# A change to a kernel

A Trainium2 kernel in raw Bass. Each change is traced through the code before it is run; then its result is given, and at the end why.

## The inputs

From the reference program:

~~~python
D_MODEL = 1024
BATCH = 1
SEQ = 2048
DEPTH = 1
DEC_BATCH = 8
DEC_SEQ = 8
PAST_LEN = 16384
PAGE_SIZE = 128
MIX_WIDTH = D_MODEL
CONV_WIDTH = MIX_WIDTH // 2
CONV_GROUPS = 8
CONV_K = 3
M_WIDTH = MIX_WIDTH - CONV_WIDTH
M_HEADS = 4
HEAD_DIM = M_WIDTH // M_HEADS
N_META = 16
CHUNK = 128
EPS = 1e-6
PROJ_SPLITS = [CONV_WIDTH, CONV_WIDTH, CONV_WIDTH, CONV_WIDTH,
               M_WIDTH, M_WIDTH, M_WIDTH, M_WIDTH, M_WIDTH,
               M_HEADS, M_HEADS]
PROJ_WIDTH = sum(PROJ_SPLITS)
kernel_name = 'hymba_conv_mlstm_decode_step'
_drawn_inputs = setup_inputs
def setup_inputs(seed: int = 0) -> dict:
    key = jax.random.key(seed)
    ks = jax.random.split(key, 16)
    f32 = jnp.float32
    return {
        'x_prompt': jax.random.normal(ks[0], (BATCH, SEQ, D_MODEL), f32),
        'x_sample': jax.random.normal(ks[1], (DEC_BATCH, DEC_SEQ, D_MODEL), f32),
        'state_conv': jax.random.normal(ks[2], (DEC_BATCH, CONV_K - 1, CONV_WIDTH), f32),
        'state_mlstm_c': 0.5 * jax.random.normal(ks[3], (DEC_BATCH, M_HEADS, HEAD_DIM, HEAD_DIM), f32),
        'state_mlstm_n': 0.5 * jax.random.normal(ks[4], (DEC_BATCH, M_HEADS, HEAD_DIM), f32),
        'state_mlstm_m': jax.random.normal(ks[5], (DEC_BATCH, M_HEADS), f32),
        'meta_tokens': jax.random.normal(ks[6], (N_META, D_MODEL), f32),
        'norm_gain': 1.0 + 0.05 * jax.random.normal(ks[7], (D_MODEL,), f32),
        'w_in': jax.random.normal(ks[8], (D_MODEL, PROJ_WIDTH), f32) * D_MODEL ** -0.5,
        'conv_w': jax.random.normal(ks[9], (CONV_K, CONV_WIDTH), f32) * CONV_K ** -0.5,
        'b_igate': 0.1 * jax.random.normal(ks[10], (M_HEADS,), f32),
        'b_fgate': jnp.linspace(3.0, 6.0, M_HEADS, dtype=f32) + 0.1 * jax.random.normal(ks[11], (M_HEADS,), f32),
        'mh_norm_gain': 1.0 + 0.05 * jax.random.normal(ks[12], (M_WIDTH,), f32),
        'w_out': jax.random.normal(ks[13], (MIX_WIDTH, D_MODEL), f32) * MIX_WIDTH ** -0.5,
        'final_norm_gain': 1.0 + 0.05 * jax.random.normal(ks[14], (D_MODEL,), f32),
    }
def setup_inputs(seed=0):
    import zlib
    import numpy as np
    out = dict(_drawn_inputs(seed))
    spreads = {}
    factors = {'meta_tokens': 2.695, 'mh_norm_gain': 5.424}
    for name, (base, spread) in spreads.items():
        noise = np.random.default_rng([zlib.crc32(name.encode()), seed]).standard_normal(out[name].shape)
        drawn = base * np.exp(spread * noise) if base else spread * noise
        out[name] = __import__('jax').numpy.asarray(drawn.astype(out[name].dtype))
    for name, factor in factors.items():
        out[name] = (out[name] * factor).astype(out[name].dtype)
    return out
~~~

## The kernel

This version passes the check below. Parts that the changes do not touch are left out, as marked.

~~~python
import concourse.bass as bass
from concourse import mybir
from contextlib import ExitStack
F32 = mybir.dt.float32
F16 = mybir.dt.float16
BF16 = mybir.dt.bfloat16
ALU = mybir.AluOpType
ACT = mybir.ActivationFunctionType
P = 128
D = 1024
KT = D // P
SEQ = 2048
# ... lines 13 to 15 left out
H = 4
CW = 512
NB, CH = 4, 4
BT = CH * P
NTOK = MIX + SEQ
EPS = 1e-6
NEG = -1.0e30
WS = 64.0
SK = float(P) ** -0.5
K, V, Q, GC, HC, GB, ZC, O, ZM = range(9)
NT = 9
# ... lines 27 to 32 left out
STATES_OUT = STATES_IN + 3 * H
PARAMS = KT + 4 * H
STAGES = 3
# ... lines 36 to 42 left out
YOPS = 7
B_T1, B_T2, B_T3, B_T4, B_21, B_22, B_11 = range(7)
SLABS = 8
SLAB_FIRST = {(1, 1): 0, (1, 2): 2, (2, 1): 4, (2, 2): 6}
T0_PRO = 0
# ... lines 48 to 56 stand in the diff
    for t in range(NT):
        names += [("mix", t)] if b == 0 else []
        names += {V: [] if first and b == 0 else ["hT"], Q: ["kT"]}.get(t, [])
    return names
def t1_uses(b, first):
    names = []
    for t in range(NT):
        names += {K: ["mix cols"] if b == 0 else [], Q: ["cols"]}.get(t, []) if first else []
        names += {Q: ["args"], GC: ["kv"], HC: ["score"], GB: ["num"], O: ["hT"]}.get(t, []) if b == 0 else []
        names += [("state", t - V)] if b == 1 and t in (V, Q, GC) else []
        names += ["gates"] if first and t == GATES_AT[b] else []
        names += ["next cols"] if first and b == NB - 2 and t == ZM else []
# ... lines 69 to 86 left out
class Order:
    def __init__(self, eng, sem):
        self.eng, self.sem, self.n, self.last = eng, sem, 0, None
    def did(self, instruction):
        instruction.then_inc(self.sem, 1)
        self.n += 1
        self.last = (self.sem, self.n)
    def mark(self, instruction, sem, value):
        self.last = (sem, value)
    def settle(self):
        if self.last:
            self.eng.wait_ge(*self.last)
# ... lines 99 to 103 left out
def build(nc, x_prompt, x_sample, state_conv, state_c, state_n, state_m, meta, norm_gain, w_in, conv_w,
# ... lines 105 to 107 left out
    with ctx:
        ctx.enter_context(nc.allow_non_contiguous_dma(reason="small parameters and states"))
        def sb(name, shape, dt=F32):
            return ctx.enter_context(nc.sbuf_tensor(name, shape, dt))
        def sem(name):
            return ctx.enter_context(nc.semaphore(name))
        xTh, xTl = sb("xTh", [P, KT, NTOK], F16), sb("xTl", [P, KT, NTOK], F16)
        Wh, Wl = sb("Wh", [P, NT, KT, P], F16), sb("Wl", [P, NT, KT, P], F16)
        Wg = sb("Wg", [P, KT, P], F16)
        mparts = sb("mparts", [64 + H, NTOK], BF16)
# ... lines 118 to 121 left out
        wst = [sb(f"wst{i}", [P, KT, P]) for i in range(STAGES)]
        flat = [w[:, :, :].rearrange("p k c -> p (k c)") for w in wst]
        wgst = sb("wgst", [P, KT, 2 * H])
# ... lines 125 to 127 left out
        xtmp = [xmore[:, i * BT:(i + 1) * BT] for i in range(2)]
        fgain = sb("fgain", [P, D])
        ident, ones = sb("ident", [P, P]), sb("ones", [P, P])
        identb, maskb = sb("identb", [P, P], BF16), sb("maskb", [P, P], BF16)
# ... lines 132 to 137 stand in the diff
        npo = par[:, STATES_IN:STATES_IN + H]
        cpo = par[:, STATES_IN + H:STATES_OUT].rearrange("p (j h) -> p h j", h=H)
        gain, mhg = par[:, STATES_OUT:STATES_OUT + KT], par[:, STATES_OUT + KT:STATES_OUT + KT + H]
        cwt = par[:, STATES_OUT + KT + H:].rearrange("p (j h) -> p h j", h=H)
# ... lines 142 to 195 left out
        yops = [[w_pair(Wh, Q), w_pair(Wl, Q), w_pair(Wh, HC), w_pair(Wl, HC)],
                [w_pair(Wh, ZC), w_pair(Wl, ZC), flat[2].bitcast(F16)[:, 0:YOPS * 2 * P], cs16[:, 0:YOPS * 2 * P]]]
        bank = [ctx.enter_context(nc.psum_tensor(f"bank{i}", [P, BT], F32)) for i in range(8)]
        PB, T0, T1, A, S, N = bank[0:2], bank[2], bank[3], bank[4], bank[5], bank[6:8]
        T1_END = t1(H, 0, "args", False) - t1_uses(0, False).index("args")
        SMP = [T1, PB[0]]
        CHAINS = [(A, S, N[0]), (PB[0], PB[1], N[1])]
        par_in, states_in, bias_in, gate_in, fg_in, cs_in = (sem(n) for n in (
# ... lines 204 to 210 stand in the diff
        x_sq, x_ms, x_rs = sem("x_sq"), sem("x_ms"), sem("x_rs")
        x_high, x_low = sem("x_high"), sem("x_low")
        tile_done, p_free = sem("tile_done"), [sem("p0_free"), sem("p1_free")]
        t0_full, t0_free, t1_full, t1_free = sem("t0_full"), sem("t0_free"), sem("t1_full"), sem("t1_free")
        a_full, a_free, s_full, s_free = sem("a_full"), sem("a_free"), sem("s_full"), sem("s_free")
        e_full, e_ready, n_full, n_free = sem("e_full"), sem("e_ready"), sem("n_full"), sem("n_free")
        arg_ready, dp_ready = sem("arg_ready"), sem("dp_ready")
        g_logits, g_abs, g_exp, g_ln, rows_ready = (
            sem(n) for n in ("g_logits", "g_abs", "g_exp", "g_ln", "rows_ready"))
        sel_ready, q_scaled, gc_used = sem("sel_ready"), sem("q_scaled"), sem("gc_used")
        tanh_zc, tanh_zm, g_done = sem("tanh_zc"), sem("tanh_zm"), sem("g_done")
        rec_ready, h_sq, h_ms, h_rs = sem("rec_ready"), sem("h_sq"), sem("h_ms"), sem("h_rs")
        yc_ready, yc_high, yc_low, ym_high, ym_low = (
            sem(n) for n in ("yc_ready", "yc_high", "yc_low", "ym_high", "ym_low"))
        y_out_c, y_out_m = sem("y_out_c"), sem("y_out_m")
        mx_q, mx_tanh_zc, mx_tanh_zm, mx_gc_used, mx_g = (
            sem(n) for n in ("mx_q", "mx_tanh_zc", "mx_tanh_zm", "mx_gc_used", "mx_g"))
        mx_rec, mx_sq, mx_ms, mx_rs, mx_yc, mx_yc_high, mx_yc_low, mx_ym_high, mx_ym_low = (
            sem(n) for n in ("mx_rec", "mx_sq", "mx_ms", "mx_rs", "mx_yc", "mx_yc_high", "mx_yc_low",
                             "mx_ym_high", "mx_ym_low"))
        mx_out_c, mx_out_m, mx_v_wide, mx_n, mx_states, cs_out = (
            sem(n) for n in ("mx_out_c", "mx_out_m", "mx_v_wide", "mx_n", "mx_states", "cs_out"))
        cn_meta, cn_out, dve_step, act_step, pool_step, out_sem = (
            sem(n) for n in ("cn_meta", "cn_out", "dve_step", "act_step", "pool_step", "out_sem"))
        wo_sums, wo_high, wo_low, wo_out, wo_ops_in, finals, rows_out = (
            sem(n) for n in ("wo_sums", "wo_high", "wo_low", "wo_out", "wo_ops_in", "finals", "rows_out"))
        wo_in = [sem(f"wo_in{i}") for i in range(STAGES)]
        y_sums, y_sums_high, y_sums_low, y_out_s = (
            sem(n) for n in ("y_sums", "y_sums_high", "y_sums_low", "y_out_s"))
        y_in, r_in, b_store = ([sem(f"{n}{i}") for i in range(2)] for n in ("y_in", "r_in", "b_store"))
        smp_y_in, smp_r_in, smp_full, smp_added, smp_store = (
            sem(n) for n in ("smp_y_in", "smp_r_in", "smp_full", "smp_added", "smp_store"))
        prod_done, p1_copied, x_plus, s6_out, u7_out, c11_out, c12_out, c21_out, c22_out = (
            sem(n) for n in ("prod_done", "p1_copied", "x_plus", "s6_out", "u7_out", "c11_out", "c12_out", "c21_out", "c22_out"))
        b_sq, b_ms, b_rs, b_out, b_last = (sem(n) for n in ("b_sq", "b_ms", "b_rs", "b_out", "b_last"))
# ... lines 246 to 307 left out
        def _(sp):
# ... lines 309 to 383 left out
            sp.dma_start(fgain[:, :], final_gain.rearrange("(o d) -> o d", o=1).broadcast_to([P, D])).then_inc(fg_in, 16)
# ... lines 385 to 393 left out
            for third, ops in enumerate(((B_T1, B_T4), (B_T2, B_21), (B_T3, B_22))):
                sp.wait_ge(tile_done, NT * (NB * (H - 1) + third + 1))
# ... lines 396 to 401 left out
            sp.wait_ge(tile_done, NT * (NB * H - 1) + V + 1)
# ... lines 403 to 416 left out
            sp.wait_ge(tile_done, NT * (NB * H - 1) + GB + 1)
            load_y(0)
            sp.wait_ge(cs_out, 16 * H)
            sp.wait_ge(tile_done, NT * NB * H)
# ... lines 421 to 434 left out
        def _(pool):
            made = [0]
            def step(ins):
                ins.then_inc(pool_step, 1)
                made[0] += 1
                pool.wait_ge(pool_step, made[0])
            pool.memset(biasg[:, :], 0.0).then_inc(bias_clear, 1)
            pool.wait_ge(bias_clear, 1)
            step(pool.memset(ident[:, :], 0.0))
            step(pool.affine_select(out=ident[:, :], in_=ident[:, :], compare_op=ALU.not_equal, fill=1.0, base=0,
                                    pattern=[[-1, P]], channel_multiplier=1))
            step(pool.memset(halves[:, :], -0.5))
            pool.memset(Wg[:, :, :], 0.0).then_inc(const, 1)
            pool.wait_ge(const, 1)
            def x_power(unit):
                n = MIX if unit == 0 else P
                pool.wait_ge(x_sq, unit + 1)
# ... lines 452 to 467 stand in the diff
            step(pool.memset(mst[:, :], 0.0))
            step(pool.memset(rows[0:32, :], 0.0))
            step(pool.memset(rows[32:GR, :], 1.0))
            x_power(3)
            for tile, first_of, rest, start in ((restart, chunks(restart), 1.0, 0.0), (remix, samples(remix), 1.0, 0.0),
                                               (forget, forget[:, :].rearrange("p (b t) -> p b t", t=DS), 0.0, NEG)):
                step(pool.memset(tile[:, :], rest))
                step(pool.memset(first_of[:, :, 0], start))
# ... lines 476 to 483 stand in the diff
                                    pattern=[[1, P]], channel_multiplier=-1))
            step(pool.tensor_copy(mixmask[:, :], maskb[0:MIX, 0:MIX]))
            step(pool.memset(v1[:, :, P:DV1], 1.0))
            step(pool.memset(um[:, 0:2], 0.0))
            step(pool.memset(v1m[:, P:DV1], 1.0))
            step(pool.memset(rbm[:, :], 0.0))
            step(pool.memset(qm[:, :], 0.0))
            for at, n in SEGS[1:]:
                step(pool.affine_select(out=mixmask[:, at:at + n], in_=mixmask[:, at:at + n], compare_op=ALU.is_ge,
                                        fill=NEG, base=-at, pattern=[[0, n]], channel_multiplier=1))
            step(pool.memset(segind[:, :], 1.0))
            step(pool.affine_select(out=segind[:, :], in_=segind[:, :], compare_op=ALU.is_ge, fill=0.0, base=-META,
                                    pattern=[[-DS, DB]], channel_multiplier=1))
            pool.affine_select(out=segind[:, :], in_=segind[:, :], compare_op=ALU.is_ge, fill=0.0, base=META + DS - 1,
# ... lines 498 to 509 stand in the diff
                ops = y_ops[2 * b:2 * b + 2, bass.ds(g, 1), :, :].rearrange("r g p e -> p (r g) e")
                src = yst[:, part, :, :, :].rearrange("p (r m) s t -> p r (m s t)", r=2)
                if part:
                    pool.dma_start(ops[:, :, A12 * 2 * P:(A22 + 1) * 2 * P], src).then_inc(out, 16)
                else:
                    pool.dma_start(ops[:, :, 0:2 * P], src[:, :, 0:2 * P]).then_inc(out, 16)
            def y_operands(g, b):
                n = nth(g, b)
                for i, (op, x, y) in enumerate(((S1, y_quarter(yc[:, :], 1), y_quarter(dp[:, :], 1)),
# ... lines 519 to 521 left out
                    pool.tensor_tensor(ysum[:, :, op - S1, :], x, y, ALU.add if op == S1 else ALU.subtract).then_inc(y_sums, 1)
                    pool.wait_ge(y_sums, n * 4 + (i + 1))
            def store_sums(g, b):
                pool.wait_ge(y_sums_high, nth(g, b) + 1)
                parts = ysumst[:, :, :, :, :].rearrange("p r o s t -> p (r o) s t")
                pool.tensor_tensor(parts[:, :, 1, :], ysum[:, :, :, :].rearrange("p r o t -> p (r o) t"), parts[:, :, 0, :],
                                   ALU.subtract).then_inc(y_sums_low, 1)
# ... lines 529 to 531 left out
            def output_sums(slab):
                pool.wait_ge(wo_in[slab % STAGES], slab_loads(slab))
# ... lines 534 to 536 left out
                for op, x, y in ((B_T1, b12, b11), (B_T2, b22, sums[:, B_T1, :]), (B_T3, b22, b12), (B_T4, b21, sums[:, B_T2, :])):
                    pool.tensor_tensor(sums[:, op, :], x, y, ALU.subtract).then_inc(wo_sums, 1)
                    pool.wait_ge(wo_sums, 4 * slab + op + 1)
            def store_mixed(g, part):
                done, out = ((mx_yc_low, mx_out_c), (mx_ym_low, mx_out_m))[part]
# ... lines 542 to 565 stand in the diff
                if first and b == 0:
                    x_power(9)
                if b == 0:
                    store_mixed(g, 0)
                if b == 1:
                    pool.wait_ge(mx_states, g + 1)
                    dst = c_s[:, bass.ds(g, 1), :, :].rearrange("b h d v -> d (b h) v")
                    pool.dma_start(dst, cs[:, :, 0:P]).then_inc(cs_out, 16)
# ... lines 574 to 599 stand in the diff
                pool.wait_ge(r_in[n % 2], 32 * (n // 2 + 1))
                pool.wait_ge(p1_copied, n + 1)
                z1, z2 = Z[n % 2]
                for part in (z1[:, BT:D], z2[:, BT:D], z2[:, 0:BT]):
                    pool.tensor_tensor(part, part, p1s[n % 2], ALU.add).then_inc(x_plus, 1)
# ... lines 605 to 641 left out
        def _(pe):
            mm = nc.tensor.matmul
            def split_product(out, wh, wl, k0, k1, tok, n):
                for k in range(k0, k1):
# ... lines 646 to 648 left out
                    last = mm(out, wl[:, k, :], xh, start=False, stop=(k == KT - 1))
                return last
            def value_product(out, tok, n):
                for k in range(KT):
# ... lines 653 to 655 left out
                    last = mm(out, xl, Wh[:, V, k, :], start=False, stop=(k == KT - 1))
# ... lines 657 to 659 left out
            def use_t1(count):
                pe.wait_ge(t1_free, count)
            def gates(units, tok, n, count):
# ... lines 663 to 665 left out
                for k in range(KT):
                    mm(T1[:, 0:n], Wg[:, k, :], xTh[:, k, tok:tok + n], start=(k == 0), stop=False)
                    last = mm(T1[:, 0:n], Wg[:, k, :], xTl[:, k, tok:tok + n], start=False, stop=(k == KT - 1))
                last.then_inc(t1_full, 1)
            def columns(units, n, count):
# ... lines 671 to 677 left out
                mm(T1[:, 256:256 + DB * H], ones[0:H, :], drl[:, :], start=True, stop=True).then_inc(t1_full, 1)
            def transposed(src, count):
                use_t0(count)
                for c in range(CH):
                    last = nc.tensor.transpose(T0[:, c * P:(c + 1) * P], src[:, c * P:(c + 1) * P], ident[:, :])
                last.then_inc(t0_full, 1)
            def chunk(g, b, c, first):
# ... lines 685 to 698 left out
                last = mm(out, eh[:, c * P:(c + 1) * P], cn[:, :], start=False, stop=True)
# ... lines 700 to 722 left out
            def at_end(g, b, t, first):
# ... lines 724 to 736 left out
                if t == GC:
# ... lines 738 to 740 left out
                    for c in range(CH):
                        cc = slice(c * P, (c + 1) * P)
                        last = mm(S[:, cc], kf[:, cc], qf[:, cc], start=True, stop=True)
# ... lines 744 to 787 left out
            def pe_block(g, b, first):
                for t in range(NT):
# ... lines 790 to 800 left out
                    if t == V:
                        for c in range(CH):
                            if c == CH // 2:
                                at_half(g, b, t, first)
                            last = value_product(out[:, c * P:(c + 1) * P], tok0(b) + c * P, P)
                        last.then_inc(tile_done, 1)
                    elif first and b == 0 and t == K:
                        for c in range(CH):
# ... lines 809 to 814 left out
                            last = split_product(out[:, c * P:(c + 1) * P], Wh[:, t, :, :], Wl[:, t, :, :], 0, KT, tok0(b) + c * P, P)
# ... lines 816 to 838 left out
            for h in range(2):
# ... lines 840 to 842 left out
                for k, i, op in terms:
                    mm(SMP[h][:, :], ysmp[:, k, :], w_operand(xTh, i, op), start=(k == 0 and op == B_11), stop=False)
                    last = mm(SMP[h][:, :], ysmp[:, k, :], w_operand(xTl, i, op), start=False, stop=(k == KT - 1))
# ... lines 846 to 848 left out
            def product(n, bank_, y_op, w_op, start):
                for i in range(H):
# ... lines 851 to 855 left out
                    last = mm(bank_[:, :], yl, wh, start=False, stop=(i == H - 1), skip_group_check=not start)
# ... lines 857 to 867 left out
            for n in range(UNITS):
# ... lines 869 to 871 left out
                elif n == 1:
                    pe.wait_ge(p_free[1], H * NT * NB // 2)
# ... lines 874 to 893 left out
                if n == 0:
                    pe.wait_ge(finals, 1)
                    pe.wait_ge(smp_added, 1)
                    nc.tensor.transpose(T1[0:STATES_OUT, 0:P], par[:, 0:STATES_OUT], ident[:, :]).then_inc(t1_full, 1)
        @block.scalar
        def _(act):
            order = Order(act, act_step)
            did, mark, fn = order.did, order.mark, order.after(nc.scalar.activation)
            def x_square(unit):
                n, i = x_tokens(unit)[1], x_buffer(unit)
                act.wait_ge(x_in[i], 16 * x_loads(unit))
                mark(fn(junk[0:n, :], x_raw[i][0:n, :], ACT.Square, accum_out=ssx[0:n, unit:unit + 1]).then_inc(x_sq, 1), x_sq, unit + 1)
            def x_high_part(unit):
                n, i = x_tokens(unit)[1], x_buffer(unit)
                if unit >= X_EARLY + 2:
                    x_turned(act, unit - 2)
                elif unit >= X_EARLY:
                    act.wait_ge(x_low, 3)
                act.wait_ge(x_rs, unit + 1)
                mark(fn(x_high_rows(unit)[0:n, :], x_raw[i][0:n, :], ACT.Copy, scale=rsx[0:n, unit:unit + 1]).then_inc(x_high, 1), x_high, unit + 1)
            def gate_logits(unit, n, count):
# ... lines 915 to 917 left out
                mark(fn(gate_rows(unit, n)[0], T1[0:GR, 0:n], ACT.Identity, bias=biasg[:, :], scale=1.0 / WS).then_inc(g_logits, 1), g_logits, unit + 1)
            def gate_logs(unit, n):
                t = gate_rows(unit, n)[1]
                act.wait_ge(g_abs, unit + 1)
                mark(fn(t, t, ACT.Exp).then_inc(g_exp, 1), g_exp, unit + 1)
                mark(fn(t, t, ACT.Ln, bias=1.0).then_inc(g_ln, 1), g_ln, unit + 1)
            def columns_part(first_chunk, chunks_, n, count):
                act.wait_ge(t1_full, count + 1)
                src = T1[0:n, 0:64 * chunks_].rearrange("p (c k r) -> p c k r", k=2, r=32)[:, :, :, 0:H]
                for kind in range(2):
                    did(fn(cols[0:n, first_chunk:first_chunk + chunks_, kind, :], src[:, :, kind, :], ACT.Exp))
# ... lines 929 to 933 left out
                if first_chunk:
                    some = slice(first_chunk, first_chunk + chunks_)
                    a = T1[:, 0:64 * CH].rearrange("p (c r) -> p c r", r=64)[:, :, A_COL:A_COL + H]
                    did(fn(cols[:, some, 3, :], a, ACT.Copy))
# ... lines 938 to 945 stand in the diff
                count = t0(g, b, ("mix", t), first)
                src = T0[:, 0:MIX]
                if t in (HC, GB):
                    return
                act.wait_ge(t0_full, count + 1)
                if t == K:
                    mark(copy(kfm[:, :], src, SK / WS).then_inc(t0_free, 1), t0_free, count + 1)
                if t == V:
                    act.wait_ge(mx_v_wide, g)
                    mark(copy(v1m[:, 0:P], T0[0:MIX, 0:P], 1 / WS).then_inc(t0_free, 1), t0_free, count + 1)
                if t == Q:
                    act.wait_ge(mx_q, g)
                    mark(copy(qfm[:, :], src, 1 / WS).then_inc(t0_free, 1), t0_free, count + 1)
                if t == GC:
                    act.wait_ge(mx_gc_used, g)
                    mark(copy(gcm[:, :], src, 1 / WS).then_inc(t0_free, 1), t0_free, count + 1)
                if t == ZC:
                    act.wait_ge(mx_g, g)
                    mark(fn(tzm[:, :], src, ACT.Tanh, scale=0.5 / WS).then_inc(mx_tanh_zc, 1), mx_tanh_zc, g + 1)
                if t == O:
                    mark(fn(tom[:, :], src, ACT.Tanh, scale=0.5 / WS).then_inc(t0_free, 1), t0_free, count + 1)
                if t == ZM:
                    mark(fn(tzm[:, :], src, ACT.Tanh, scale=0.5 / WS).then_inc(mx_tanh_zm, 1), mx_tanh_zm, g + 1)
            def heads_high(g, b, count):
# ... lines 970 to 972 left out
                mark(fn(yst[:, 1, :, 0, :], chunks(dp[:, :]), ACT.Copy).then_inc(ym_high, 1), ym_high, n)
            def sums_high(g, b):
# ... lines 975 to 977 left out
                mark(fn(ysumst[:, :, :, 0, :].rearrange("p r o t -> p (r o) t"), ysum[:, :, :, :].rearrange("p r o t -> p (r o) t"),
                        ACT.Copy).then_inc(y_sums_high, 1), y_sums_high, n)
            def at_half(g, b, t, first):
# ... lines 981 to 984 left out
                if t == GC and b == 0:
                    act.wait_ge(t1_full, t1(g, b, "args", first) + 1)
                    did(fn(dpm[:, :], T1[0:MIX, 0:MIX], ACT.Exp))
                    mark(fn(ehm[:, :], T1[:, P:P + MIX], ACT.Exp).then_inc(t1_free, 1), t1_free, t1(g, b, "args", first) + 1)
# ... lines 989 to 999 left out
            def evacuate(g, b, t):
# ... lines 1001 to 1005 left out
                act.wait_ge(tile_done, n * NT + (t + 1))
                if t == K:
                    mark(copy(kf[:, :], src, SK / WS).then_inc(free, 1), free, left + 1)
                if t == V:
                    mark(copy(v1[:, :, 0:P], chunks(src), 1 / WS).then_inc(free, 1), free, left + 1)
                if t == Q:
                    act.wait_ge(q_scaled, n)
                    mark(copy(qf[:, :], src, 1 / WS).then_inc(free, 1), free, left + 1)
                if t == GC:
                    act.wait_ge(gc_used, n)
                    mark(copy(gcs[:, :], src, 1 / WS).then_inc(free, 1), free, left + 1)
                if t == ZC:
                    act.wait_ge(g_done, n)
                    mark(fn(tz[:, :], src, ACT.Tanh, scale=0.5 / WS).then_inc(tanh_zc, 1), tanh_zc, n + 1)
                if t == O:
                    mark(fn(to[:, :], src, ACT.Tanh, scale=0.5 / WS).then_inc(free, 1), free, left + 1)
                if t == ZM:
                    act.wait_ge(yc_ready, n + 1)
                    mark(fn(tz[:, :], src, ACT.Tanh, scale=0.5 / WS).then_inc(tanh_zm, 1), tanh_zm, n + 1)
            def at_end(g, b, t, first):
                n = nth(g, b)
                if t == Q:
# ... lines 1028 to 1034 left out
                    for out, src, kind, free, value in ((eh, A, 4, a_free, n * 3 + 1), (dp, dp, 3, dp_ready, n + 1 - NB)) if g else (
# ... lines 1036 to 1038 left out
                        for c in range(CH):
                            cc = slice(c * P, (c + 1) * P)
                            last = fn(out[:, cc], src[:, cc], ACT.Exp, bias=sel[:, c, kind:kind + 1])
# ... lines 1042 to 1044 left out
                if t == GB and b == 0:
                    act.wait_ge(mx_rec, g + 1)
                    mark(fn(junk[0:MIX, 0:P], T1[0:MIX, 0:P], ACT.Square, scale=hm[:, 1:2], accum_out=hm[:, 2:3]).then_inc(mx_sq, 1), mx_sq, g + 1)
                if t == ZC:
                    act.wait_ge(yc_ready, n + 1)
                    act.wait_ge(y_out_c, n * 16)
                    mark(fn(yst[:, 0, :, 0, :], chunks(yc[:, :]), ACT.Copy).then_inc(yc_high, 1), yc_high, n + 1)
                    if b == 0:
                        act.wait_ge(mx_yc, g + 1)
                        act.wait_ge(mx_out_c, g * 16)
                        mark(fn(ystm[:, 0, 0, :], ycm[:, :], ACT.Copy).then_inc(mx_yc_high, 1), mx_yc_high, g + 1)
                if t == O:
                    act.wait_ge(rec_ready, n + 1)
                    for c in range(CH):
                        last = fn(junk[:, 0:P], N[c // 2][:, (c % 2) * DV1:(c % 2) * DV1 + P], ACT.Square,
                                  scale=rec[:, c:c + 1], accum_out=hss[:, c:c + 1])
                        if c < CH - 1:
                            did(last)
                    mark(last.then_inc(h_sq, 1), h_sq, n + 1)
                if t == ZM and b == 0:
                    act.wait_ge(t1_free, t1(g, b, "hT", first) + 1)
                    act.wait_ge(mx_out_m, g * 16)
                    mark(fn(ystm[:, 1, 0, :], ymm[:, :], ACT.Copy).then_inc(mx_ym_high, 1), mx_ym_high, g + 1)
# ... lines 1068 to 1076 left out
            def output_high(slab):
                raw, high = w_raw(slab), wparts[0]
                act.wait_ge(wo_in[slab % STAGES], slab_loads(slab))
# ... lines 1080 to 1083 left out
                mark(fn(high[:, 0:4, :], wtmp, ACT.Copy, scale=WS).then_inc(wo_high, 1), wo_high, slab + 1)
            def act_block(g, b, first, following):
                if following == "weights":
                    act.wait_ge(w_low, (g + 1) * NT - 1)
# ... lines 1088 to 1092 left out
                for t in range(NT):
# ... lines 1094 to 1102 left out
                    if following == "weights":
                        act.wait_ge(tile_done, nth(g, b) * NT + (t + 1))
                        split_w(g + 1, t)
                        if t < NT - 2:
                            act.wait_ge(w_low, (g + 1) * NT + t)
# ... lines 1108 to 1113 left out
            x_square(0)
            x_square(1)
# ... lines 1116 to 1119 left out
            x_high_part(0)
            x_high_part(1)
            act.wait_ge(const, 1)
            act.wait_ge(g_gained, 1)
            did(fn(Wg[:, :, 0:H], wgst[:, :, H:2 * H], ACT.Copy, scale=WS))
            mark(fn(Wg[:, :, 32:GR], wgst[:, :, 0:H], ACT.Copy, scale=WS).then_inc(g_high, 1), g_high, 1)
            x_square(2)
# ... lines 1127 to 1138 stand in the diff
            gate_logits(1, BT, 3)
            gate_logs(1, BT)
            x_square(X_EARLY)
            for b in range(NB - 1):
                act_block(0, b, True, None)
            for g in range(1, H):
                act_block(g - 1, NB - 1, False, "weights")
# ... lines 1146 to 1149 left out
            def b_square(tile, z, n):
                mark(fn(junk[0:n, :], z, ACT.Square, accum_out=ssx[0:n, tile:tile + 1]).then_inc(b_sq, 1), b_sq, tile + 1)
            def p1_copy(n):
# ... lines 1153 to 1155 left out
                mark(fn(p1s[n % 2], CHAINS[n % 2][0][:, :], ACT.Copy, scale=1 / WS).then_inc(p1_copied, 1), p1_copied, n + 1)
# ... lines 1157 to 1170 left out
        def _(dve):
            order = Order(dve, dve_step)
            did, mark = order.did, order.mark
            tt, ts, stt, scan, copy, reciprocal, memset = (order.after(op) for op in (
# ... lines 1175 to 1178 left out
            def x_low_part(unit):
                n, x = x_tokens(unit)[1], x_raw[x_buffer(unit)]
                dve.wait_ge(x_high, unit + 1)
                mark(stt(x_low_rows(unit)[0:n, :], x[0:n, :], rsx[0:n, unit:unit + 1], x_high_rows(unit)[0:n, :], ALU.mult, ALU.subtract)
                     .then_inc(x_low, 1), x_low, unit + 1)
            def gate_abs(unit, n):
# ... lines 1185 to 1187 left out
                mark(stt(both, T1[64:64 + GR, 0:n], 1.0 / WS, both, ALU.mult, ALU.add).then_inc(t1_free, 1), t1_free, count + 1)
                f = both[0:H, :]
                mark(stt(t, f, -1.0, f, ALU.mult, ALU.min).then_inc(g_abs, 1), g_abs, unit + 1)
# ... lines 1191 to 1211 left out
            def gate_turn(unit, tok, n):
# ... lines 1213 to 1219 left out
                else:
                    dve.wait_ge(t1_free, COLS_COUNTS[unit - 1] + 1)
# ... lines 1222 to 1234 left out
                did(stt(trr[0:H, 0:n], bcum[:, 0:n], -1.0, mrow[:, 0:n], ALU.mult, ALU.subtract))
                did(tt(rl[:, 0:k], before, ends, ALU.subtract))
# ... lines 1237 to 1240 left out
            def gate_parts(tok):
                block_of, rest = slice(tok, tok + BT), lf[:, :]
                did(copy(mparts[0:H, block_of], mrow[:, :]))
                did(tt(rest, mrow[:, :], mparts[0:H, block_of], ALU.subtract))
                did(copy(mpart[:, :], rest))
                did(copy(mparts[32:GR, block_of], mpart[:, :]))
                did(tt(mparts[64:64 + H, block_of], rest, mpart[:, :], ALU.subtract))
            def each_head(segments):
# ... lines 1249 to 1255 stand in the diff
                did(copy(u[:, 0:2], um[:, META:META + 2]))
            def conv(out, g, tap):
                did(ts(out, tap(0), cwt[:, bass.ds(g, 1), 0], None, ALU.mult))
                for j in (1, 2):
                    did(stt(out, tap(j), cwt[:, bass.ds(g, 1), j], out, ALU.mult, ALU.add))
            def mixed_start(g, b, t, first):
                at = t0(g, b, ("mix", t), first)
                src = T0[:, 0:MIX]
                if t == GC:
                    tt_ = pick(cs[:, :, P], nst[:, :, bass.ds(g, 1)].rearrange("p b o -> p (b o)"))
                    mark(tt_.then_inc(mx_n, 1), mx_n, g + 1)
                if t == HC:
                    dve.wait_ge(t0_full, at + 1)
                    dve.wait_ge(t0_free, t0(g, b, ("mix", GC), first) + 1)
# ... lines 1270 to 1272 left out
                    mark(stt(useg[:, :, 2:], samples(src), 1 / WS, samples(gcm), ALU.mult, ALU.mult).then_inc(t0_free, 1), t0_free, at + 1)
                    dve.wait_ge(t0_free, at + 1)
                    mark(pick(states, useg[:, :, DS:DS + 2]).then_inc(mx_gc_used, 1), mx_gc_used, g + 1)
                if t == GB:
                    dve.wait_ge(t0_full, at + 1)
                    mark(stt(ycm[:, :], src, 1 / WS, ycm[:, :], ALU.mult, ALU.mult).then_inc(t0_free, 1), t0_free, at + 1)
                if t == ZC:
                    dve.wait_ge(mx_tanh_zc, g + 1)
                    mark(stt(zsm[:, :], tzm[:, :], 1.0, src, ALU.add, ALU.mult).then_inc(t0_free, 1), t0_free, at + 1)
                    dve.wait_ge(t0_free, at + 1)
                    mark(stt(ycm[:, :], ycm[:, :], 0.5 / WS, zsm[:, :], ALU.mult, ALU.mult).then_inc(mx_yc, 1), mx_yc, g + 1)
                if t == ZM:
                    dve.wait_ge(t0_free, t0(g, b, ("mix", O), first) + 1)
                    did(ts(tom[:, :], tom[:, :], 1.0, mhg[:, bass.ds(g, 1)], ALU.add, ALU.mult))
                    dve.wait_ge(mx_tanh_zm, g + 1)
                    mark(stt(zsm[:, :], tzm[:, :], 1.0, src, ALU.add, ALU.mult).then_inc(t0_free, 1), t0_free, at + 1)
                    dve.wait_ge(t0_free, at + 1)
                    mark(stt(Gm[:, :], tom[:, :], 0.25 / WS, zsm[:, :], ALU.mult, ALU.mult).then_inc(mx_g, 1), mx_g, g + 1)
                    dve.wait_ge(mx_g, g + 1)
                    dve.wait_ge(t1_full, t1(g, b, "hT", first) + 1)
                    mark(tt(ymm[:, :], T1[:, 0:MIX], Gm[:, :], ALU.mult).then_inc(t1_free, 1), t1_free, t1(g, b, "hT", first) + 1)
            def heads_out(g, b, at):
# ... lines 1295 to 1300 left out
                mark(tt(yst[:, 1, :, 1, :], chunks(dp[:, :]), yst[:, 1, :, 0, :], ALU.subtract).then_inc(ym_low, 1), ym_low, n)
            def update(g, b, c):
# ... lines 1303 to 1305 left out
                mark(stt(cn[:, :], cn[:, :], sel[:, c, 2:3], kv[:, 0:DV1], ALU.mult, ALU.add).then_inc(free, 1), free, n * 3 + (2 + c // 2))
            def at_half(g, b, t, first):
# ... lines 1308 to 1315 left out
                if t == GC and b == 0:
                    dve.wait_ge(t1_free, t1(g, b, "args", first) + 1)
# ... lines 1318 to 1396 left out
            def at_end(g, b, t, first):
# ... lines 1398 to 1417 left out
                if t == ZC:
# ... lines 1419 to 1421 left out
                    mark(tt(yst[:, 0, :, 1, :], chunks(yc[:, :]), yst[:, 0, :, 0, :], ALU.subtract).then_inc(yc_low, 1), yc_low, n + 1)
                if t == O:
# ... lines 1424 to 1436 left out
                    mark(ts(hms[:, :], hss[:, :], 1.0 / P, EPS, ALU.mult, ALU.add).then_inc(h_ms, 1), h_ms, n + 1)
                    dve.wait_ge(h_rs, n + 1)
                    did(tt(hf[:, :], rec[:, :], hrs[:, :], ALU.mult))
                    for i in range(2):
                        nv = N[i][:, 0:2 * DV1].rearrange("p (c v) -> p c v", c=2)[:, :, 0:P]
                        last = tt(eh[:, 2 * P * i:2 * P * (i + 1)].rearrange("p (c v) -> p c v", c=2), nv,
                                  wide(hf[:, 2 * i:2 * i + 2], P), ALU.mult)
                    mark(last.then_inc(n_free, 1), n_free, n + 1)
                if b == 0:
                    mixed_end(g, b, t, first)
                if b == 1 and t in (V, Q, GC):
                    i0, i1 = SAMPLE_ROUNDS[t - V]
                    at = t1(g, b, ("state", t - V), first)
                    dve.wait_ge(t1_full, at + 1)
                    for i in range(i0, i1):
                        ins = stt(cs[:, i, :], cs[:, i, :], dselm[:, i:i + 1], T1[:, (i - i0) * DV1:(i - i0 + 1) * DV1], ALU.mult, ALU.add)
                        if i == i1 - 1:
                            mark(ins.then_inc(t1_free, 1), t1_free, at + 1)
                        else:
                            did(ins)
                    if t == GC:
                        dve.wait_ge(t1_free, at + 1)
                        mark(pick(nst[:, :, bass.ds(g, 1)].rearrange("p b o -> p (b o)"), cs[:, :, P]).then_inc(mx_states, 1), mx_states, g + 1)
                if first:
                    if t == GATES_AT[b]:
                        gate_abs(b + 2, BT)
                    if t == ZM and TURN_AT[b] == ZM:
                        gate_turn(b + 2, tok0(b + 1), BT)
                    if t == V:
                        gate_parts(tok0(b))
                    if t == ZM and b == NB - 2:
                        gate_parts(tok0(b + 1))
            def mixed_end(g, b, t, first):
                if t == GC:
                    at = t1(g, b, "kv", first)
                    dve.wait_ge(t1_full, at + 1)
                    mark(ts(kwm[:, :], T1[0:MIX, 0:P], selm[:, 1:2], None, ALU.mult).then_inc(t1_free, 1), t1_free, at + 1)
                if t == HC:
                    at = t1(g, b, "score", first)
                    dve.wait_ge(t1_full, at + 1)
                    mark(tt(dpm[:, :], dpm[:, :], T1[0:MIX, 0:MIX], ALU.mult).then_inc(t1_free, 1), t1_free, at + 1)
                if t == HC:
                    dve.wait_ge(t0_free, t0(g, b, ("mix", V), first) + 1)
                    mark(tt(v1x[:, :, :], v1m[:, :].unsqueeze(1).broadcast_to([MIX, DB, DV1]), wide(segind[:, :], DV1), ALU.mult)
                         .then_inc(mx_v_wide, 1), mx_v_wide, g + 1)
                if t == GB:
# ... lines 1483 to 1485 left out
                    mark(copy(cn[:, :], T1[:, 2 * P:2 * P + DV1]).then_inc(cn_meta, 1), cn_meta, g + 1)
# ... lines 1487 to 1491 left out
                    mark(ts(hm[:, 3:4], hm[:, 2:3], 1.0 / P, EPS, ALU.mult, ALU.add).then_inc(mx_ms, 1), mx_ms, g + 1)
                    dve.wait_ge(mx_rs, g + 1)
                    did(tt(hm[:, 5:6], hm[:, 1:2], hm[:, 4:5], ALU.mult))
                    mark(ts(hnm[:, :], T1[0:MIX, 0:P], hm[:, 5:6], None, ALU.mult).then_inc(t1_free, 1), t1_free, at + 1)
                if t == ZC:
                    dve.wait_ge(mx_yc_high, g + 1)
                    mark(tt(ystm[:, 0, 1, :], ycm[:, :], ystm[:, 0, 0, :], ALU.subtract).then_inc(mx_yc_low, 1), mx_yc_low, g + 1)
                if t == ZM:
                    dve.wait_ge(mx_ym_high, g + 1)
                    mark(tt(ystm[:, 1, 1, :], ymm[:, :], ystm[:, 1, 0, :], ALU.subtract).then_inc(mx_ym_low, 1), mx_ym_low, g + 1)
            def output_low(slab):
# ... lines 1503 to 1506 left out
                mark(stt(low[:, 0:4, :], wtmp, WS, high[:, 0:4, :], ALU.mult, ALU.subtract).then_inc(wo_low, 1), wo_low, slab + 1)
            def dve_block(g, b, first, following):
                for t in range(NT):
# ... lines 1510 to 1519 left out
                    if first:
                        if t in X_PARTS[b]:
                            x_low_part(X_PARTS[b][t])
                    at_end(g, b, t, first)
                    if following == "weights":
                        split_w(g + 1, t)
                    if (g, b) in SLAB_FIRST and t in (GB, ZM):
                        output_low(SLAB_FIRST[g, b] + (t == ZM))
# ... lines 1528 to 1530 left out
            dve.wait_ge(const, 1)
            did(memset(selh[:, :], 0.0))
            for q in range(4):
                did(copy(selh[32 * q:32 * q + H, :], ident[32 * q:32 * q + H, 32 * q:32 * q + H]))
# ... lines 1535 to 1540 stand in the diff
            dve.wait_ge(g_high, 1)
            did(stt(Wg[:, :, 64:64 + H], wgst[:, :, H:2 * H], WS, Wg[:, :, 0:H], ALU.mult, ALU.subtract))
# ... lines 1543 to 1552 stand in the diff
            gate_scan(0, 0, MIX)
            split_w(0, 1)
            gate_abs(1, BT)
            gate_turn(0, 0, MIX)
            split_w(0, 2)
# ... lines 1558 to 1561 left out
            for g in range(1, H):
                dve_block(g - 1, NB - 1, False, "weights")
# ... lines 1564 to 1569 left out
            def b_mean(tile, n):
                dve.wait_ge(b_sq, tile + 1)
                mark(ts(msx[0:n, tile:tile + 1], ssx[0:n, tile:tile + 1], 1.0 / D, EPS, ALU.mult, ALU.add).then_inc(b_ms, 1), b_ms, tile + 1)
            def b_final(tile, z, n):
                dve.wait_ge(b_rs, tile + 1)
                mark(stt(z, z, rsx[0:n, tile:tile + 1], fgain[0:n, :], ALU.mult, ALU.mult).then_inc(b_out, 1), b_out, tile + 1)
            def add_bank(z, bank_, done, value):
                mark(stt(z, bank_, 1 / WS, z, ALU.mult, ALU.add).then_inc(done, 1), done, value)
# ... lines 1578 to 1586 left out
            for n in range(UNITS):
# ... lines 1588 to 1618 left out
                if n == 0:
                    dve.wait_ge(t1_full, T1_END + 1)
                    mark(copy(prow[0:STATES_OUT, :], T1[0:STATES_OUT, 0:P]).then_inc(rows_out, 1), rows_out, 1)
# ... lines 1622 to 1625 left out
            for h in range(2):
                half = slice(h * BT, (h + 1) * BT)
                z = Z[n % 2][0][:, half]
                mark(stt(z, z, rsx[:, 2 * UNITS:2 * UNITS + 1], fgain[:, half], ALU.mult, ALU.mult).then_inc(b_out, 1), b_out, 2 * UNITS + 1 + h)
# ... lines 1630 to 1650 left out
~~~

## The check

Each version is built for the chip and then run in the instruction-level simulator with its race detector on. The run must end, and the outputs must be finite and agree with the reference within bounds. A version can fail by a data race, a semaphore race, a deadlock, NaN or inf, wrong values, a read of memory that it has not written, or a refusal by the build. The simulator fills memory that was never written with NaN and refuses most reads of bytes that still belong to an earlier tile. The race detector takes semaphore waits and drains, with what follows from them, as order. Queue order serves between TensorE's matmuls and transposes, except in the row-tile case below; on another engine it does not order a compute instruction's write after an earlier compute instruction's read, whatever the distance. It also counts as data races, when nothing orders them, two engines on one PSUM bank and 32-partition quadrant, reads included; two matmuls from different row tiles of one tiling mode into one bank and quadrant; and two Pool instructions in which different Q7 cores both read or both write the same 16 partitions, the cores being counted from each operand's start partition. A wait on an engine's compute instruction covers its earlier compute instructions. Most reads of SBUF or PSUM bytes last written under another tensor's name are refused, padding included.

## Change 1, to the kernel above

~~~diff
--- before.py
+++ after.py
@@ -48,9 +48,9 @@
 T1_PRO = 4
 X_SQUARE = [{Q: 6, GC: 7, HC: 8, ZC: 9, O: 10}, {K: 11, V: 12, GC: 13, HC: 14}, {K: 15, V: 16}]
 X_PARTS = [{Q: 5, GC: 6, HC: 7, GB: 8, O: 9, ZM: 10}, {V: 11, Q: 12, HC: 13, GB: 14}, {V: 15, Q: 16}]
-GATES_AT = [ZC, HC, HC]
-SCAN_AT = [O, ZC, ZC]
-TURN_AT = [ZM, O, O]
+GATES_AT = [ZC, GC, GC]
+SCAN_AT = [O, GB, GB]
+TURN_AT = [ZM, ZC, ZC]
 SPLIT_AT_HALF = {Q: (4,), GC: (5,), HC: (6,), GB: (7,), ZC: (8,)}
 def t0_uses(b, first):
     names = []
@@ -132,6 +132,7 @@
         mixmask = sb("mixmask", [MIX, MIX], BF16)
         segind = sb("segind", [MIX, DB])
         selh, seln = sb("selh", [P, H]), sb("seln", [P, H])
+        wgain = sb("wgain", [P, KT])
         prow, par = sb("prow", [P, P]), sb("par", [P, STATES_OUT + PARAMS])
         nst = par[:, 0:DB * H].rearrange("p (b h) -> p b h", h=H)
         cst = par[:, DB * H:STATES_IN].rearrange("p (b j h) -> p h (b j)", j=2, h=H)
@@ -204,7 +205,7 @@
             "par_in", "states_in", "bias_in", "gate_in", "fg_in", "cs_in"))
         x_in = [sem(f"x_in{i}") for i in range(X_EARLY + 1)]
         xt_in = [sem(f"xt_in{i}") for i in range(3)]
-        w_gained, g_gained = sem("w_gained"), sem("g_gained")
+        g_gained = sem("g_gained")
         w_in_s = [sem(f"w_in{i}") for i in range(STAGES)]
         const, rows_const, const2, bias_clear = (sem(n) for n in ("const", "rows_const", "const2", "bias_clear"))
         w_high, w_low, g_high, g_low = sem("w_high"), sem("w_low"), sem("g_high"), sem("g_low")
@@ -452,16 +453,11 @@
                 pool.tensor_scalar(msx[0:n, unit:unit + 1], ssx[0:n, unit:unit + 1], 1.0 / D, EPS, ALU.mult, ALU.add).then_inc(x_ms, 1)
                 pool.wait_ge(x_ms, unit + 1)
                 pool.tensor_tensor(rsx[0:n, unit:unit + 1], msx[0:n, unit:unit + 1], halves[0:n, 0:1], ALU.pow).then_inc(x_rs, 1)
-            def gain_w(g, t):
-                pool.wait_ge(w_in_s[t % STAGES], g * (16 * NT // STAGES) + 16 * (t // STAGES + 1))
-                w = wst[t % STAGES]
-                pool.tensor_tensor(w[:, :, :], w[:, :, :], gain.unsqueeze(2).broadcast_to([P, KT, P]), ALU.mult).then_inc(w_gained, 1)
             x_power(0)
             x_power(1)
             pool.wait_ge(t1_free, 1)
             pool.wait_ge(gate_in, 16)
             pool.tensor_tensor(wgst[:, :, :], wgst[:, :, :], gain.unsqueeze(2).broadcast_to([P, KT, 2 * H]), ALU.mult).then_inc(g_gained, 1)
-            gain_w(0, 0)
             x_power(2)
             step(pool.memset(ones[:, :], 1.0))
             step(pool.memset(trr, 0.0))
@@ -476,8 +472,6 @@
             pool.memset(carry, 0.0).then_inc(rows_const, 1)
             pool.wait_ge(rows_const, 1)
             x_power(4)
-            gain_w(0, 1)
-            gain_w(0, 2)
             step(pool.memset(mparts[:, :], 0.0))
             step(pool.memset(maskb[:, :], 0.0))
             step(pool.affine_select(out=maskb[:, :], in_=maskb[:, :], compare_op=ALU.is_ge, fill=NEG, base=0,
@@ -498,12 +492,8 @@
                                pattern=[[DS, DB]], channel_multiplier=-1).then_inc(const2, 1)
             pool.wait_ge(const2, 1)
             x_power(5)
-            gain_w(0, 3)
-            gain_w(0, 4)
-            gain_w(0, 5)
             for unit in range(6, 9):
                 x_power(unit)
-                gain_w(0, unit)
             def store_y(g, b, part):
                 done, out = ((yc_low, y_out_c), (ym_low, y_out_m))[part]
                 pool.wait_ge(done, nth(g, b) + 1)
@@ -542,24 +532,18 @@
                 pool.wait_ge(done, g + 1)
                 dst = y_mid[bass.ds(g + H * part, 1), :, :, 0:MIX].rearrange("k p s t -> p (k s) t")
                 pool.dma_start(dst, ystm[:, part, :, :]).then_inc(out, 16)
-            def pool_block(g, b, first, following):
-                def weights(*tiles):
-                    for t in tiles if following == "weights" else ():
-                        gain_w(g + 1, t)
+            def pool_block(g, b, first):
                 for unit in ((), (11, 12), (15, 16))[b] if first else ():
                     x_power(unit)
-                weights(K, V)
                 if not (first and b == 0):
                     store_y(g if b else g - 1, b - 1 if b else NB - 1, 1)
                     y_operands(g if b else g - 1, b - 1 if b else NB - 1)
-                weights(Q)
                 for unit in ((), (13,), ())[b] if first else ():
                     x_power(unit)
                 if not (first and b == 0):
                     store_sums(g if b else g - 1, b - 1 if b else NB - 1)
                 for unit in ((), (14,), ())[b] if first else ():
                     x_power(unit)
-                weights(GC, HC, GB)
                 if b == 0:
                     pool.wait_ge(mx_ms, g + 1)
                     pool.tensor_tensor(hm[:, 4:5], hm[:, 3:4], halves[0:MIX, 0:1], ALU.pow).then_inc(mx_rs, 1)
@@ -574,26 +558,24 @@
                 if (g, b) in SLAB_FIRST:
                     output_sums(SLAB_FIRST[g, b])
                 store_y(g, b, 0)
-                weights(ZC, O)
                 if (g, b) in SLAB_FIRST:
                     output_sums(SLAB_FIRST[g, b] + 1)
                 if first and b == 0:
                     x_power(10)
                 pool.wait_ge(h_ms, nth(g, b) + 1)
                 pool.tensor_tensor(hrs[:, :], hms[:, :], halves[:, :], ALU.pow).then_inc(h_rs, 1)
-                weights(ZM)
                 if b == 0:
                     store_mixed(g, 1)
                 if b == NB - 1:
                     pool.wait_ge(s_free, nth(g, b) * 3 + 3)
                     pool.dma_start(c_p[0, bass.ds(g, 1), :, :].rearrange("h d v -> d (h v)"), cn[:, 0:P]).then_inc(cn_out, 16)
             for b in range(NB - 1):
-                pool_block(0, b, True, None)
+                pool_block(0, b, True)
             for g in range(1, H):
-                pool_block(g - 1, NB - 1, False, "weights")
+                pool_block(g - 1, NB - 1, False)
                 for b in range(NB - 1):
-                    pool_block(g, b, False, None)
-            pool_block(H - 1, NB - 1, False, None)
+                    pool_block(g, b, False)
+            pool_block(H - 1, NB - 1, False)
             store_y(H - 1, NB - 1, 1)
             y_operands(H - 1, NB - 1)
             def residuals(n):
@@ -938,8 +920,13 @@
                     did(fn(cols[:, some, 4, :], T1[:, 256 + CH * H:256 + 2 * CH * H].rearrange("p (c h) -> p c h", h=H), ACT.Copy))
                 mark(fn(out, T1[:, 256:256 + k * H].rearrange("p (c h) -> p c h", h=H), ACT.Exp).then_inc(t1_free, 1), t1_free, count + 1)
             def split_w(g, t):
-                act.wait_ge(w_gained, g * NT + (t + 1))
-                mark(fn(Wh[:, t, :, :], wst[t % STAGES][:, :, :], ACT.Copy, scale=WS).then_inc(w_high, 1), w_high, g * NT + (t + 1))
+                act.wait_ge(w_in_s[t % STAGES], g * (16 * NT // STAGES) + 16 * (t // STAGES + 1))
+                act.wait_ge(t1_free, 1)
+                for k in range(KT):
+                    last = fn(Wh[:, t, k, :], wst[t % STAGES][:, k, :], ACT.Copy, scale=wgain[:, k:k + 1])
+                    if k < KT - 1:
+                        did(last)
+                mark(last.then_inc(w_high, 1), w_high, g * NT + (t + 1))
             def copy(out, src, scale):
                 return fn(out, src, ACT.Copy, scale=scale)
             def mixed_start(g, b, t, first):
@@ -1127,12 +1114,12 @@
             split_w(0, 0)
             x_high_part(2)
             x_square(3)
+            x_high_part(3)
+            x_square(4)
             act.wait_ge(bias_in, 16 * 3)
             gate_logits(0, MIX, 1)
-            x_high_part(3)
-            x_square(4)
+            x_high_part(4)
             mixed_start(0, 0, K, True)
-            x_high_part(4)
             gate_logs(0, MIX)
             split_w(0, 1)
             split_w(0, 2)
@@ -1249,7 +1236,11 @@
                 return selh[0:H, :].unsqueeze(1).broadcast_to([H, segments, H])
             def split_w(g, t):
                 dve.wait_ge(w_high, g * NT + (t + 1))
-                mark(stt(Wl[:, t, :, :], wst[t % STAGES][:, :, :], WS, Wh[:, t, :, :], ALU.mult, ALU.subtract).then_inc(w_low, 1), w_low, g * NT + (t + 1))
+                for k in range(KT):
+                    last = stt(Wl[:, t, k, :], wst[t % STAGES][:, k, :], wgain[:, k:k + 1], Wh[:, t, k, :], ALU.mult, ALU.subtract)
+                    if k < KT - 1:
+                        did(last)
+                mark(last.then_inc(w_low, 1), w_low, g * NT + (t + 1))
             def mixed_conv(g):
                 conv(ycm[:, 0:META], g, lambda j: um[:, j:j + META])
                 conv(samples(ycm), g, lambda j: useg[:, :, j:j + DS])
@@ -1535,6 +1526,7 @@
             did(copy(identb[:, :], ident[:, :]))
             did(ts(seln[:, :], selh[:, :], -1.0, None, ALU.mult))
             dve.wait_ge(t1_full, 1)
+            did(ts(wgain[:, :], T1[:, 0:KT], WS, None, ALU.mult))
             mark(copy(par[:, STATES_OUT:], T1[:, 0:PARAMS]).then_inc(t1_free, 1), t1_free, 1)
             x_low_part(0)
             x_low_part(1)
@@ -1543,10 +1535,10 @@
             mark(stt(Wg[:, :, 96:96 + H], wgst[:, :, 0:H], WS, Wg[:, :, 32:GR], ALU.mult, ALU.subtract).then_inc(g_low, 1), g_low, 1)
             split_w(0, 0)
             x_low_part(2)
+            x_low_part(3)
             dve.wait_ge(rows_const, 1)
             dve.wait_ge(bias_in, 16 * 3)
             gate_abs(0, MIX)
-            x_low_part(3)
             x_low_part(4)
             dve.wait_ge(t1_full, 3)
             mark(copy(par[:, 0:STATES_IN], T1[:, 0:STATES_IN]).then_inc(t1_free, 1), t1_free, 3)
~~~

### Trace

1. Hunks in order.
- GATES_AT, SCAN_AT and TURN_AT move one or more tiles earlier for b=1 and b=2. The T1 use list, `gate_abs`, scan and turn follow.
- New SBUF tensor `wgain` [P, 8], F32.
- Semaphore `w_gained` goes.
- Pool loses `gain_w` (in-place scaling of `wst`) in the prologue and in `pool_block`, whose `following` argument goes too.
- ACT `split_w` waits on `w_in_s` and `t1_free`, and does 8 slices with `scale=wgain[:, k:k+1]`.
- ACT prologue: `x_high_part(3)` and `x_square(4)` before `gate_logits(0)`; `x_high_part(4)` before `mixed_start`.
- DVE `split_w` does 8 slices; `wgain` is made from T1; `x_low_part(3)` goes before the `rows_const` wait.

2. Who writes `wgain`? `did(ts(wgain[:, :], T1[:, 0:KT], WS, None, ALU.mult))` runs after `dve.wait_ge(t1_full, 1)`. The next copy puts the same T1 columns 0..7 at `par[:, STATES_OUT:]`, and `gain` is exactly `STATES_OUT:STATES_OUT + KT`. So wgain = 64·gain with the same [p, k] layout. One PSUM input and an SBUF output are legal for VectorE.

3. Is `wgain` complete when ACT reads it? The copy goes through `order.after`, as the other wrapped ops do, and `did` has set `last` to a `dve_step` value; so the copy waits for the `ts` to finish before it raises `t1_free` to 1. ACT does `act.wait_ge(t1_free, 1)`. DVE's own slices come after that settle chain too. The Trainium skill (VectorE page) says the DRAIN does not make a same-engine read-after-write safe; here the `dve_step` wait stands between them.

4. Can another increment meet `t1_free` ≥ 1? The second increment, `gate_abs(0)` with count 1, is on DVE after the first. ACT's T1 increments answer later `t1_full` values, whose PE work waits in `use_t1`. The value 1 is met by one increment.

5. Is `wst` protected now? For g=0, t=0 the wait is `w_in_s[0]` ≥ 16; t=4 gives `w_in_s[1]` ≥ 32; t=8 gives `w_in_s[2]` ≥ 48. At g=1, t=0 it is 48+16=64; at g=3, t=8 it is 144+48=192. These are the old Pool values, three loads per stage per head. ACT reads after the DMA, DVE reads after `w_high`, which follows ACT's wait, so DVE is ordered after the load. The reload waits in SP are left out. Any reload keyed on `w_low` covers both readers, since `w_low` follows `w_high`. Pool no longer touches these bytes in the weight phase.

6. Semaphore counts in the slices: k=0..6 call `did(last)`, each adding 1 to `act_step` or `dve_step`; k=7 increments only `w_high` or `w_low`, and `mark` names that value g·9+t+1. Every slice settles on the previous, so the one increment covers all 8. A double increment on the last slice? `if k < KT - 1` prevents it.

7. Values: formerly fp32(w·gain)·64; now fp32(w·(64·gain)), where 64 is a power of two. High and low use the same product. ACT Copy with a [P,1] scale is already used in `x_high_part`. Two tensor inputs and one pointer scalar in DVE's `stt` all start at partition 0. `wgst` is still gained by Pool from `par`, so the gate weights are not scaled twice.

8. Removed Pool waits: only `w_in_s`. What else leaned on them? `g_gained` has its own `t1_free` and `gate_in` waits. The memsets of rows, trr, carry, mparts and maskb are fenced by `rows_const` and `const2`; before `const2` the removed calls waited only on input loads of tiles 0..2. `output_sums` waits for `wo_in` itself. `x_power` waits `x_sq`. No compute order came from `w_in_s` for tiles 0..2.

9. Prologue cycle? ACT: `x_square(3)`, `x_high_part(3)` needs `x_rs` 4, from Pool `x_power(3)`, needing `x_sq` 4, already issued. DVE `x_low_part(3)` needs `x_high` 4, which ACT gives before `gate_logits(0)`. Pool's `rows_const` comes after `x_power(3)` and before `x_power(4)`, so neither DVE nor ACT is stuck. `x_high_part(4)` needs `x_rs` 5, from `x_power(4)`, which needs `x_sq` 5; ACT issues that before `gate_logits`. `gate_abs(0)` needs `g_logits` 1 and no `x_high` 5, and DVE's `x_low_part(4)` follows it. The chain is acyclic. The storage of `x_high_rows(4)` is left out; on the printed lines nothing links it to `kfm`.

10. GATES_AT = GC at b=1, b=2: are the x rows ready? Unit b+2 for b=1 covers block 2, x units 9..12; X_PARTS puts 12 at Q, one tile before GC. For b=2, unit 16 is at Q as well. Block 0 has the same gap (8 at GB, gates at ZC). DVE issues `x_low_part` for Q before its GC wait.

11. T1 order at b=1, t=GC: `t1_uses` now gives ("state", 2) and then "gates". DVE `at_end` serves the state round first, then `gate_abs`. Does PE issue in that order? Its calls are in left-out lines. The other order would wait for a T1 count that never comes. This is the tightest new adjacency, since HC held no state use; nothing printed contradicts it. At b=2 GC holds only "gates".

12. Row reuse: `gate_parts(tok0(b))` at V uses `mrow` and `lf` on DVE, before the scan at GB on the same engine with settles. Could ACT's logits at GC overtake it? ACT's Q-end reads the argument bank A, whose matmuls for this block need `mparts`; the exact waits are left out, though both HC and GC lie after that point. At b=1 PE's gates also follow the state round freed by DVE.

13. Scan at GB is two tiles after GC, as ZC was after HC. Turn at ZC follows the scan and, by `dve.wait_ge(t1_free, COLS_COUNTS[unit - 1] + 1)`, the block's columns at Q. All orders of gates, scan and turn hold. Space grows by 32 bytes per partition; the total cannot be formed.

14. Weighing: no printed line gives a fault. The riskiest new access is ACT's read of `wgain`, closed by `act.wait_ge(t1_free, 1)` behind the settled copy. The remaining doubt is the unseen PE order of state and gates at GC, which would give a deadlock. The forecast is a pass.

Verdict before the run: it passes the check (chance of passing: 81 in 100).

### Result

The version failed with a data race.

~~~text
RaceCondition: Single-core race (core 0)
WRITE(mparts) without proper synchronization with prior op WRITE(mparts) which is Pool instruction #34, but this WRITE is only synchronized with Pool instructions through #33.
Prior Instruction I-422 :  PL Memset out=[dt.bfloat16@mparts_set:[[2128, 68], [1, 2128]]] mode=Const constant=0  update:S[pool_step]++1
Current Instruction I-11141 : DVE TensorCopy wait:S[w_low]>=4 out=[dt.bfloat16@mparts_set+80:[[2128, 4], [1, 512]]] in=[dt.float32@u_set:[[514, 4], [1, 512]]]  update:S[dve_step]++1
~~~

## Trying a fix

The message names two writes of `mparts`. Pool #34 is `step(pool.memset(mparts[:, :], 0.0))`, which stands after `x_power(4)`. The later one is a DVE copy at column offset 80, the first copy of `gate_parts(tok0(b))` at V in block 0, covered only through Pool #33. Its wait, `w_low` >= 4, settles on `split_w(0, 3)`. Before the change, that split followed `w_gained` >= 4, raised by `gain_w(0, 3)` behind `pool.wait_ge(const2, 1)`; `w_high` and `w_low` passed this order on. Removing `gain_w` and `w_gained` cut the chain: `w_in_s` says nothing of the `mparts` memset, and `t1_free` says nothing of the Pool constants. A repair must restore that edge. ACT's tile-3 split is the best place, since its increment carries the order to DVE and to waiters on `w_low` 4, for the constants written beside `mparts` too.

~~~diff
--- before.py
+++ after.py
@@ -922,4 +922,6 @@
             def split_w(g, t):
                 act.wait_ge(w_in_s[t % STAGES], g * (16 * NT // STAGES) + 16 * (t // STAGES + 1))
+                if g == 0 and t == GC:
+                    act.wait_ge(const2, 1)
                 act.wait_ge(t1_free, 1)
                 for k in range(KT):
~~~

`const2` follows every stepped Pool memset, #34 included, so `w_high` 4 and then `w_low` 4 put the DVE copy after it. No cycle is likely: before `const2` Pool needs `x_sq` 5 at most, and ACT issues `x_square(4)` earlier. No count or space changes. The old chain had the same edge at the same tile. What remains is a hidden second fault, such as the unseen PE order at GC or another order lost with `w_gained`. Chance of passing: 82 in 100.

The patched version passed the check.

The run confirms that ACT's wait for `const2` at tile 3 restores the lost order; the patched version was not run on a chip. The patch cures the fault. It holds ACT's tile-3 split, and whatever ACT issues after it, until the Pool constants are made. The calls of `split_w(0, 3)` stand in left-out lines: the message's `w_low` >= 4 shows that DVE's call comes before the copy, and the run that passed shows that the new wait closes no cycle. One clause is too wide: `t1_free` 1 comes after `dve.wait_ge(const, 1)`, so it does cover `ident`, `halves` and `Wg`, though not `mparts`.

## Why change 1 failed

The rule comes from the check and its message: a write must be synchronised with the earlier write of another engine to the same bytes. The Trainium skill (architecture overview) says that the engines run in parallel unless a semaphore stands between them.

Before the change, `w_gained` protected these lines, although it was named for the weights. `x_power(5)` also follows the memset, but DVE takes unit 5 only at Q (`{Q: 5, ...}`), after V, so it could not stand in.

On a chip a late memset could erase `mparts` values; how likely that timing is was not run.

The trace in hindsight. Step 8 went wrong. It asked which waits were removed with `gain_w` ("Removed Pool waits: only `w_in_s`") and never which increment went with them: `.then_inc(w_gained, 1)`.

It also claimed that `mparts` is "fenced by `rows_const` and `const2`". The memset comes after `pool.wait_ge(rows_const, 1)`, so that semaphore cannot cover it, and no printed DVE line waits for `const2` before V of block 0.

Step 12 named `gate_parts` at V, but checked only `mrow` and `lf`, not the other writer of `mparts`. Setting Pool's order (memset, `const2`, `x_power(5)`, `gain_w(0, 3)`) against DVE's `gate_parts(tok0(b))` at V would have shown the lost edge.

The doubt in steps 11 and 14 about state and gates at GC is not a fault: the patched version keeps those tables and passes. Step 14's "no printed line gives a fault" is false: both writes of `mparts` and the removed edge between them are printed. That no left-out wait takes the place of this edge is shown by the message.

To carry over. When a change removes an engine's step from a producer chain, list the increments that go as well as the waits, and check which earlier writes of that engine, such as constant memsets, reached their next writer or reader only through them.
